# A change to a kernel

A Trainium2 kernel in Tile. Each change is traced through the code before it is run; then its result is given, and at the end why.

## The inputs

From the reference program:

~~~python
D_MODEL = 1024
BATCH = 1
SEQ = 512
DEPTH = 1
DEC_BATCH = 8
DEC_SEQ = 4
PAST_LEN = 4096
PAGE_SIZE = 128
HG_HEADS = 4
HG_DK = 128
HG_DV = 128
HG_CHUNK = 64
MLA_HEADS = 4
QK_NOPE = 128
QK_ROPE = 64
V_DIM = 128
Q_LORA = 768
KV_LORA = 256
ROPE_THETA = 10000.0
Q_BLOCK = 128
D_FF = 2816
EPS = 1e-6
HG_KW = HG_HEADS * HG_DK
HG_WIDTH = HG_HEADS * HG_DV
MLA_WIDTH = MLA_HEADS * V_DIM
MIX_WIDTH = HG_WIDTH + MLA_WIDTH
IN_SIZES = (HG_KW, HG_KW, HG_WIDTH, HG_WIDTH, Q_LORA, KV_LORA, QK_ROPE)
IN_WIDTH = sum(IN_SIZES)
IN_OFFSETS = [int(v) for v in np.cumsum(IN_SIZES)[:-1]]
N_NORMS = 6
kernel_name = "hymba_hgrn2_mla_macaron_step"
_drawn_inputs = setup_inputs
def setup_inputs(seed: int = 0) -> dict:
    key = jax.random.key(seed)
    ks = jax.random.split(key, 20)
    n_pages = PAST_LEN // PAGE_SIZE
    n_used = DEC_BATCH * n_pages
    n_pool = (5 * n_used) // 4
    nrm = lambda k, shape, s: jax.random.normal(k, shape, dtype=jnp.float32) * s
    page_table = jax.random.permutation(ks[5], n_pool)[:n_used].reshape(DEC_BATCH, n_pages).astype(jnp.int32)
    return {
        "x_prompt": nrm(ks[0], (BATCH, SEQ, D_MODEL), 1.0),
        "x_sample": nrm(ks[1], (DEC_BATCH, DEC_SEQ, D_MODEL), 1.0),
        "cache_kv_latent": nrm(ks[2], (DEPTH, n_pool, PAGE_SIZE, KV_LORA), 1.0),
        "cache_k_rope": nrm(ks[3], (DEPTH, n_pool, PAGE_SIZE, QK_ROPE), 1.0),
        "state_hgrn": nrm(ks[4], (DEPTH, DEC_BATCH, HG_HEADS, HG_DK, HG_DV), 0.5),
        "page_table": page_table,
        "hgrn_lb_logits": nrm(ks[6], (DEPTH + 1, HG_KW), 0.5),
        "norm_g": 1.0 + nrm(ks[7], (DEPTH, N_NORMS, D_MODEL), 0.1),
        "w_ffn_gate": nrm(ks[8], (DEPTH, 2, D_MODEL, D_FF), D_MODEL ** -0.5),
        "w_ffn_up": nrm(ks[9], (DEPTH, 2, D_MODEL, D_FF), D_MODEL ** -0.5),
        "w_ffn_down": nrm(ks[10], (DEPTH, 2, D_FF, D_MODEL), D_FF ** -0.5),
        "w_in": nrm(ks[11], (DEPTH, D_MODEL, IN_WIDTH), D_MODEL ** -0.5),
        "q_norm_g": 1.0 + nrm(ks[12], (DEPTH, Q_LORA), 0.1),
        "w_q_up": nrm(ks[13], (DEPTH, Q_LORA, MLA_HEADS, QK_NOPE + QK_ROPE), Q_LORA ** -0.5),
        "kv_norm_g": 1.0 + nrm(ks[14], (DEPTH, KV_LORA), 0.1),
        "w_kv_up": nrm(ks[15], (DEPTH, KV_LORA, MLA_HEADS, QK_NOPE + V_DIM), KV_LORA ** -0.5),
        "hg_norm_g": 1.0 + nrm(ks[16], (DEPTH, HG_DV), 0.1),
        "w_out": nrm(ks[17], (DEPTH, MIX_WIDTH, D_MODEL), MIX_WIDTH ** -0.5),
    }
def setup_inputs(seed=0):
    import zlib
    import numpy as np
    out = dict(_drawn_inputs(seed))
    spreads = {}
    factors = {'cache_k_rope': 3.51, 'q_norm_g': 3.498}
    for name, (base, spread) in spreads.items():
        noise = np.random.default_rng([zlib.crc32(name.encode()), seed]).standard_normal(out[name].shape)
        drawn = base * np.exp(spread * noise) if base else spread * noise
        out[name] = __import__('jax').numpy.asarray(drawn.astype(out[name].dtype))
    for name, factor in factors.items():
        out[name] = (out[name] * factor).astype(out[name].dtype)
    return out
~~~

## The kernel

This version passes the check below. Parts that the changes do not touch are left out, as marked.

~~~python
import numpy as np
from contextlib import ExitStack, contextmanager
import concourse.bass as bass
import concourse.tile as tile
from concourse import mybir
from concourse._compat import with_exitstack
F32 = mybir.dt.float32
F32R = mybir.dt.float32r
BF16 = mybir.dt.bfloat16
I32 = mybir.dt.int32
U8 = mybir.dt.uint8
AF = mybir.ActivationFunctionType
ALU = mybir.AluOpType
AX = mybir.AxisListType
P = 128
D = 1024
KD = D // P
TP = 512
NB = 8
NT = 4
TS = NB * NT
T = TP + TS
HS = (256, T - 256)
HM = max(HS)
DFF = 2816
NF = DFF // P
FCH = (((0, 8), (8, 7), (15, 7)), ((0, 6), (6, 6), (12, 5), (17, 5)))
NH = 4
R = 256
RD = 64
QL = 768
KQ = QL // P
PAST = 4096
PAGE = 128
NPG = PAST // PAGE
ROWS = 8
NBLK = PAST * NB // (P * ROWS)
EPS = 1e-6
SCALE = 1.0 / float(np.sqrt(192.0))
NEG = -1e30
STAG = 3
PTB, PEB, QNB = 2, 2, 1
QB, DRATE = 1, 0.9
KHB, CHB, STB = 2, 2, 1
NAT_D, NAT_N = 8, 8
POOL_D, POOL_M, POOL_N = 4, 4, 4
LEVELS = (64, 32, 16, 8, 4, 2, 1)
C_ID, C_COS, C_SIN, C_RST, C_CAUS, C_NEW, C_VB, C_P8 = np.cumsum([0, 128, T, T, T, 128, TS, NB]).tolist()
C_W = C_P8 + 1
V_QG, V_KVG, V_HGG, V_LB = 48, 54, 56, 57
V_N = 65
def _constants():
# ... lines 53 to 55 left out
    pos = np.concatenate([np.arange(TP), PAST + np.tile(np.arange(NT), NB)]).astype(np.float32)
# ... lines 57 to 83 left out
):
    nc = tc.nc
    sb = ctx.enter_context(tc.tile_pool(name="sb", bufs=1))
    act = ctx.enter_context(tc.tile_pool(name="act", bufs=1))
    pp = ctx.enter_context(tc.tile_pool(name="pp", bufs=1, space=bass.MemoryType.PSUM))
    dr = ctx.enter_context(tc.tile_pool(name="dr", bufs=1, space=bass.MemoryType.DRAM))
    cur = [sb]
    def table(name):
        tc.keep_in_program_order(nc.scalar.preload_act_table_set(name))
    halves = (slice(0, HS[0]), slice(HS[0], T))
    BOTH = (0, 1)
    def mk(shape, dt, tag, bufs=1, pool=None):
        return (pool or cur[-1]).tile(shape, dt, name=tag, tag=tag, bufs=bufs)
    @contextmanager
    def scope(name):
        with tc.tile_pool(name=name, bufs=1) as p_:
            cur.append(p_)
            yield p_
            cur.pop()
    def ps(name, tag="ps"):
        return pp.tile([P, 512], F32, name=name, tag=tag, bufs=4)
    def f32(ap):
        return ap.bitcast(F32)
    def actslot(name, x, dt=F32, shape=None):
        return mk(shape or [P, KD, HS[x]], dt, name + "ab"[x], pool=act)
    ident = mk([P, P], F32, "ident")
    nc.scalar.dma_start(ident, cf[:, C_ID : C_ID + P])
    h = [actslot("h", x) for x in BOTH]
    def hslices(lo, n):
        out = []
        for x in BOTH:
            o = halves[x].start
            a, b = max(lo, o), min(lo + n, halves[x].stop)
            if a < b:
                out.append((x, slice(a - o, b - o), slice(a - lo, b - lo)))
        return out
# ... lines 120 to 131 left out
    ones = mk([P, P], F32, "ones")
# ... lines 133 to 139 left out
    lb = mk([P, NH], F32, "lb")
    lb1 = mk([P, NH], F32, "lb1")
# ... lines 142 to 146 left out
    with scope("cst"):
# ... lines 148 to 162 left out
        nc.vector.tensor_scalar(out=lb1, in0=lb, scalar1=-0.5, scalar2=0.5, op0=ALU.mult, op1=ALU.add)
        nc.vector.tensor_tensor(lb, lb, lb1, op=ALU.add)
# ... lines 165 to 179 left out
        nc.gpsimd.tensor_copy(msk, mskf)
    def gcol(j):
        return gv[:, j : j + 1]
    def split(hi, lo, src):
        nc.scalar.copy(hi, src)
        nc.vector.tensor_tensor(lo, src, f32(hi), op=ALU.subtract)
    def tmp(tag, n, bufs=2, pool=sb):
        return mk([P, HM], F32, tag, bufs, pool=pool)[:, :n]
    def sumsq(srcs):
        n = srcs[0].shape[-1]
        acc = tmp("ssq", n)
        for k, s in enumerate(srcs):
            if k == 0:
                nc.scalar.activation(acc, s, AF.Square)
            else:
                q = tmp("sq1", n)
                nc.scalar.activation(q, s, AF.Square)
                nc.vector.tensor_tensor(acc, acc, q, op=ALU.add)
        return allsum(acc)
    def allsum(acc):
        pr = ps("pr")
        n = acc.shape[-1]
        nc.tensor.matmul(pr[:, :n], ones, acc, start=True, stop=True)
        return pr[:, :n]
    def rstd(out, ss, n, r=None):
        t = tmp("rs_t", out.shape[-1])
        if r is None:
            nc.scalar.activation(t, ss, AF.Ln, scale=1.0 / n, bias=epst)
            nc.scalar.activation(out, t, AF.Exp, scale=-0.5)
        else:
            nc.vector.tensor_tensor(t, r, r, op=ALU.mult)
            nc.vector.scalar_tensor_tensor(t, ss, 1.0 / n, t, op0=ALU.mult, op1=ALU.mult)
            nc.scalar.activation(t, t, AF.Ln, scale=1.0, bias=epst)
            nc.scalar.activation(t, t, AF.Exp, scale=-0.5)
            nc.vector.tensor_tensor(out, t, r, op=ALU.mult)
    def scaled_split(hi, lo, src, g):
        nc.scalar.mul(hi, src, g)
        nc.vector.scalar_tensor_tensor(lo, src, g, f32(hi), op0=ALU.mult, op1=ALU.subtract)
    def make_u(norm, x):
        h_ = actslot("uh", x, F32R)
        l_ = actslot("ul", x, F32R)
        r = tmp("rn" + "ab"[x], HS[x], 1)
        for k in range(KD):
            scaled_split(h_[:, k], l_[:, k], h[x][:, k], gcol(norm * 8 + k))
        rstd(r, sumsq([h[x][:, k] for k in range(KD)]), D)
        return h_, l_, r
    wcnt = [0, 0]
    def weight(srcs, kt, bufs=0):
        w = mk([P, 8, P], F32, "wraw", 3, pool=sb)
        if bufs:
            wh = mk([P, 8, P], F32R, "whx", bufs)
            wl = mk([P, 8, P], F32R, "wlx", bufs)
        else:
            wh = mk([P, 8, P], F32R, "wh", 2, pool=sb)
            wl = mk([P, 8, P], F32R, "wl", 2, pool=sb)
        n = P // len(srcs)
        for i, s in enumerate(srcs):
            nc.sync.dma_start(w[:, :kt, i * n : (i + 1) * n], s)
        wcnt[0] += 1
        nc.scalar.copy(wh[:, :kt], w[:, :kt])
        eng = nc.gpsimd if wcnt[1] and wcnt[0] % POOL_D < wcnt[1] else nc.vector
        eng.tensor_tensor(wl[:, :kt], w[:, :kt], f32(wh[:, :kt]), op=ALU.subtract)
        return wh, wl, kt
    def mm3(out, pairs):
        n = 0
        last = 3 * len(pairs) - 1
        for (ah, al), (bh, bl) in pairs:
            for a, b in ((ah, bh), (ah, bl), (al, bh)):
                nc.tensor.matmul(out, a, b, start=n == 0, stop=n == last)
                n += 1
    def gemm(wt, act_):
        wh, wl, kt = wt
        acc = ps("acc", "acc")
        n = act_[0].shape[-1]
        mm3(acc[:, :n], [((wh[:, k], wl[:, k]), (act_[0][:, k], act_[1][:, k])) for k in range(kt)])
        return acc[:, :n]
    def wcols(w, k0, kt, c0, n=P):
        return w[k0 * P : (k0 + kt) * P, c0 : c0 + n].rearrange("(k p) f -> p k f", p=P)
    def scale_sq(acc, mT, d, g, norm):
        q = acc if d == 0 else tmp("sq1", acc.shape[-1])
        nc.scalar.activation(q, mT[:, d], AF.Square)
        if d:
            nc.vector.tensor_tensor(acc, acc, q, op=ALU.add)
        nc.scalar.mul(mT[:, d], mT[:, d], g[:, norm * 8 + d : norm * 8 + d + 1])
    def post(x, mT, acc, r):
        s = tmp("s_post", HS[x])
        rstd(s, allsum(acc), D, r)
        for k in range(0, KD, 2):
            ks = slice(k, k + 2)
            nc.vector.tensor_tensor(mT[:, ks], mT[:, ks], s[:, None, :].broadcast_to([P, 2, HS[x]]), op=ALU.mult)
            nc.vector.tensor_tensor(h[x][:, ks], h[x][:, ks], mT[:, ks], op=ALU.add)
    def ffn(i, n_pre, n_post, xs):
        u = {x: make_u(n_pre, x) for x in xs}
        r2 = {}
        for x in xs:
            r2[x] = tmp("rh" + "ab"[x], HS[x], 1, cur[-1])
            nc.vector.tensor_scalar_mul(r2[x], u[x][2], 0.5)
        mT = {x: actslot("m", x) for x in xs}
        for c, (f0, nf) in enumerate(FCH[i]):
            hh = {x: mk([P, FCH[i][0][1], HS[x]], F32R, "hh" + "ab"[x]) for x in xs}
            hl = {x: mk([P, FCH[i][0][1], HS[x]], F32R, "hl" + "ab"[x]) for x in xs}
            for j in range(nf):
                f = f0 + j
                wg_ = weight([wcols(w_g[i], 0, KD, f * P)], KD)
                ga = {x: gemm(wg_, u[x]) for x in xs}
                wu_ = weight([wcols(w_u[i], 0, KD, f * P)], KD)
                up = {x: gemm(wu_, u[x]) for x in xs}
                for x in xs:
                    s = tmp("sil", HS[x], 3, cur[-1])
                    t = tmp("sit", HS[x], 2, cur[-1])
                    nc.vector.tensor_tensor(s, ga[x], r2[x], op=ALU.mult)
                    nc.scalar.activation(t, s, AF.Tanh)
                    nc.vector.scalar_tensor_tensor(s, t, 1.0, s, op0=ALU.add, op1=ALU.mult)
                    nc.vector.tensor_tensor(s, s, up[x], op=ALU.mult)
                    split(hh[x][:, j], hl[x][:, j], s)
                yield
            last = c == len(FCH[i]) - 1
            if last:
                table("natural_log_exp_and_others")
                sacc = {x: tmp("ssm" + "ab"[x], HS[x], 1, cur[-1]) for x in xs}
            groups = [(d,) for d in range(KD)] if not last or len(xs) == 1 else [(d,) for d in range(KD - STAG)] + [tuple(range(KD - STAG, KD))]
            for grp in groups:
                wts = {d: weight([wcols(w_d[i], f0, nf, d * P)], nf, bufs=STAG if len(grp) > 1 else 0) for d in grp}
                for x in xs:
                    for d in grp:
                        acc = gemm(wts[d], (hh[x], hl[x]))
                        if c == 0:
                            nc.scalar.copy(mT[x][:, d], acc)
                        else:
                            nc.vector.tensor_tensor(mT[x][:, d], mT[x][:, d], acc, op=ALU.add)
                        if last:
                            scale_sq(sacc[x], mT[x], d, gq, n_post)
                yield
        for x in xs:
            post(x, mT[x], sacc[x], u[x][2])
    with scope("ffn0"):
        for _ in ffn(0, 0, 1, BOTH):
            pass
    wcnt[1] = POOL_M
    U = [make_u(2, x) for x in BOTH]
    hsp = [dr.tile([P, KD, HS[x]], F32, name="hsp%d" % x, tag="hsp%d" % x) for x in BOTH]
    for x in BOTH:
        nc.sync.dma_start(hsp[x], h[x])
    oT = [actslot("m", x) for x in BOTH]
    def unspill(x):
        h[x] = actslot("h", x)
        nc.sync.dma_start(h[x], hsp[x])
    dK = ctx.enter_context(tc.tile_pool(name="dk", bufs=1))
    qsT = mk([P, 3, NB, NT, NH], F32, "qsT", pool=dK)
    kss = mk([P, 3, TS], F32, "kss", pool=dK)
    cns = mk([TS, R], F32, "cns", pool=dK)
    q2 = qsT.rearrange("p j b t h -> p j (b t h)")
    def project(x):
        unspill(x)
        oh = actslot("uh", x, F32R)
        ol = actslot("ul", x, F32R)
        for k in range(KD):
            split(oh[:, k], ol[:, k], oT[x][:, k])
        mT = actslot("m", x)
        sacc = tmp("ssp", HS[x], 1, dK)
        for d in range(KD):
            acc = gemm(weight([wcols(w_o, 0, KD, d * P)], KD), (oh, ol))
            nc.scalar.copy(mT[:, d], acc)
            scale_sq(sacc, mT, d, gv, 3)
            yield
        post(x, mT, sacc, None)
    def store(x):
        for i in range(5):
            n = P if i < 4 else TS
            for x_, src, dst in hslices(i * P, n):
                if x_ != x:
                    continue
                m = src.stop - src.start
                yt = mk([P, D], F32, "yt", 2)
                for q in range(2):
                    py = ps("py")
                    for k in range(4):
                        nc.tensor.transpose(py[:m, k * P : (k + 1) * P], h[x][:, 4 * q + k, src], ident)
                    nc.scalar.copy(yt[:m, q * 512 : (q + 1) * 512], py[:m])
                nc.sync.dma_start(y_p[i * P + dst.start : i * P + dst.stop, :] if i < 4 else y_s, yt[:m])
    with scope("mix"):
        Kh = mk([P, 3, T], F32R, "ha", pool=act)
        Kl = mk([P, 3, T], F32R, "hb", pool=act)
# ... lines 363 to 365 left out
        Cnh = mk([P, 4, R], F32R, "Cnh")
        Cnl = mk([P, 4, R], F32R, "Cnl")
        qh = [mk([P, KQ, HS[x]], F32R, "qh%d" % x) for x in BOTH]
        ql = [mk([P, KQ, HS[x]], F32R, "ql%d" % x) for x in BOTH]
        s_q = [mk([P, HS[x]], F32, "s_q%d" % x) for x in BOTH]
        def zgemm(srcs):
            w = weight(srcs, KD)
            return [gemm(w, U[x]) for x in BOTH]
        def rope(dst, src):
            sw = mk([P, T], F32, "rp_sw")
            for a in range(4):
                b = a ^ 1
                nc.scalar.copy(sw[32 * a : 32 * a + 32], src[32 * b : 32 * b + 32])
            nc.vector.tensor_tensor(sw, sw, sinT, op=ALU.mult)
            nc.vector.tensor_tensor(dst, src, cosT, op=ALU.mult)
            nc.vector.tensor_tensor(dst, dst, sw, op=ALU.add)
        with scope("kv"):
            zc = mk([P, 2, T], F32, "zc")
            s_kv = mk([P, T], F32, "s_kv")
            for j in range(2):
                a = zgemm([wcols(w_in, 0, KD, 2816 + j * P)])
                for x, hs in enumerate(halves):
                    nc.scalar.copy(zc[:, j, hs], a[x])
            a = zgemm([wcols(w_in, 0, KD, 3072, RD)] * 2)
            krz = mk([P, T], F32, "krz")
            krT = mk([P, T], F32, "krT")
            for x, hs in enumerate(halves):
                nc.vector.tensor_tensor(krz[:, hs], a[x], U[x][2], op=ALU.mult)
            ssqa = [mk([P, HS[x]], F32, "ssqq%d" % x) for x in BOTH]
            def cq(j):
                a = zgemm([wcols(w_in, 0, KD, 2048 + j * P)])
                for x in BOTH:
                    scaled_split(qh[x][:, j], ql[x][:, j], a[x], gcol(V_QG + j))
                    q = tmp("sq1", HS[x])
                    nc.scalar.activation(ssqa[x] if j == 0 else q, a[x], AF.Square)
                    if j:
                        nc.vector.tensor_tensor(ssqa[x], ssqa[x], q, op=ALU.add)
            for j in range(3):
                cq(j)
            for x, hs in enumerate(halves):
                rstd(s_kv[:, hs], sumsq([zc[:, j, hs] for j in range(2)]), R, U[x][2])
            ckT = mk([P, 2, T], F32, "ckT")
            for j in range(2):
                nc.vector.scalar_tensor_tensor(ckT[:, j], zc[:, j], gcol(V_KVG + j), s_kv, op0=ALU.mult, op1=ALU.mult)
                split(Kh[:, j], Kl[:, j], ckT[:, j])
            rope(krT, krz)
            split(Kh[:, 2], Kl[:, 2], krT)
            for j in range(3, KQ):
                cq(j)
            for x in BOTH:
                rstd(s_q[x], allsum(ssqa[x]), QL, U[x][2])
            for i in range(5):
                n = P if i < 4 else TS
                po = ps("po")
                for j, (s, m) in enumerate(((ckT[:, 0], P), (ckT[:, 1], P), (krT[0:RD], RD))):
                    nc.tensor.transpose(po[:n, j * P : j * P + m], s[:, i * P : i * P + n], ident[:m, :m])
                cn = mk([P, R + RD], F32, "cn", 2)
                nc.scalar.copy(cn[:n], po[:n, : R + RD])
                if i < 4:
                    split(Cnh[:, i], Cnl[:, i], cn[:, :R])
                else:
                    nc.vector.tensor_copy(cns, cn[:n, :R])
                dst = (ckv_p[i * P : (i + 1) * P], kr_p[i * P : (i + 1) * P]) if i < 4 else (ckv_s, kr_s)
                nc.sync.dma_start(dst[0], cn[:n, :R])
                nc.sync.dma_start(dst[1], cn[:n, R:])
            for j in range(2):
                nc.vector.tensor_copy(kss[:, j], ckT[:, j, TP:])
            nc.vector.tensor_copy(kss[0:RD, 2], krT[0:RD, TP:])
        def hgrn(hd):
            def zcol(z, off):
                a = zgemm([wcols(w_in, 0, KD, off + hd * P)])
                for x, hs in enumerate(halves):
                    nc.vector.tensor_tensor(z[:, hs], a[x], U[x][2], op=ALU.mult)
# ... lines 439 to 441 left out
            nc.scalar.activation(sg, q, AF.Tanh, scale=0.5)
            nc.vector.scalar_tensor_tensor(q, sg, 1.0, q, op0=ALU.add, op1=ALU.mult)
# ... lines 444 to 447 left out
            nc.scalar.activation(f, k, AF.Tanh, scale=0.5)
            nc.vector.tensor_scalar(out=f, in0=f, scalar1=lb1[:, hd : hd + 1], scalar2=lb[:, hd : hd + 1], op0=ALU.mult, op1=ALU.add)
            nc.vector.tensor_scalar(out=k, in0=f, scalar1=-0.5, scalar2=0.5, op0=ALU.mult, op1=ALU.add)
# ... lines 451 to 466 left out
            nc.scalar.activation(sg, gt, AF.Tanh, scale=0.5)
            nc.vector.scalar_tensor_tensor(gt, sg, 1.0, gt, op0=ALU.add, op1=ALU.mult)
            A = mk([P, 4, P], F32, "g_A")
# ... lines 470 to 472 left out
            for l, m in enumerate(LEVELS + (0,)):
                if m:
                    n = (T if m <= 2 else TP) // (2 * m)
                    E = mk([P, T], F32, "g_E", 2)
                    X = mk([P, T], F32, "g_X", 2)
                    def v4(t):
                        return t[:, : n * 2 * m].rearrange("p (n t m) -> p n t m", t=2, m=m)
# ... lines 480 to 505 left out
            nc.vector.scalar_tensor_tensor(k, k, 2.0, kd, op0=ALU.mult, op1=ALU.mult)
# ... lines 507 to 515 left out
            nc.vector.tensor_scalar_mul(q, q, 0.5)
# ... lines 517 to 520 left out
            S = None
            for c in range(4):
# ... lines 523 to 533 left out
                S = S2
# ... lines 535 to 554 left out
        with scope("hg"):
# ... lines 556 to 559 left out
            hgc = mk([P, 1], F32, "hgc")
            nc.vector.tensor_scalar_mul(hgc, gcol(V_HGG), 0.5)
            for hd in range(NH):
                hgrn(hd)
        with scope("at2"):
# ... lines 565 to 568 left out
            wkv = actslot("uh", 1, F32, [P, 2, 1024])
            nc.sync.dma_start(wkv, w_kv.rearrange("(k p) f -> p k f", p=P))
            for g in range(2):
                pu = ps("pu")
                for i in range(2):
                    for j in range(2):
                        nc.tensor.transpose(pu[:, (2 * i + j) * P : (2 * i + j + 1) * P], wkv[:, j, (2 * g + i) * 256 : (2 * g + i) * 256 + P], ident)
                split(ukh[:, 2 * g : 2 * g + 2, :], ukl[:, 2 * g : 2 * g + 2, :], pu.rearrange("p (h r) -> p h r", h=2))
            wv = wkv.rearrange("p k (h c) -> p k h c", h=NH)[:, :, :, P:]
            for j in range(2):
                split(uvh[:, j], uvl[:, j], wv[:, j])
# ... lines 580 to 582 left out
            Q = [(qh[x], ql[x]) for x in BOTH]
            with scope("rp"):
# ... lines 585 to 595 left out
            att = ExitStack()
            att.enter_context(scope("at3"))
            qlt = {}
            def prep(hd, x):
                w = weight([wq[:, :, hd, :P]], KQ)
                a = gemm(w, Q[x])
                n = HS[x]
                qn = tmp("qn", n, 1, cur[-1])
                qnh = mk([P, HM], F32R, "qnh", QNB)[:, :n]
                qnl = mk([P, HM], F32R, "qnl", QNB)[:, :n]
                nc.vector.tensor_tensor(qn, a, s_q[x], op=ALU.mult)
                split(qnh, qnl, qn)
                if hd % 2 == 0:
                    qlt[x, hd // 2] = actslot(("ul", "uh")[hd // 2], 1, F32R, [P, 2, 2, 2, n])
                qlr = qlt[x, hd // 2][:, hd % 2]
                for j in range(2):
                    a = ps("acc", "acc")
                    js = slice(j * P, (j + 1) * P)
                    mm3(a[:, :n], [((ukh[:, hd, js], ukl[:, hd, js]), (qnh, qnl))])
                    split(qlr[:, 0, j], qlr[:, 1, j], a[:, :n])
                    if x == 1:
                        nc.scalar.copy(qsT[:, j, :, :, hd], a[:, n - TS : n].rearrange("p (b t) -> p b t", b=NB))
            def soft(hd, x):
# ... lines 619 to 623 left out
                for qt in (q0, q0 + 1):
                    qs = slice(qt * P, (qt + 1) * P)
                    ls = slice((qt - q0) * P, (qt - q0 + 1) * P)
                    N = (qt + 1) * P
# ... lines 628 to 640 left out
                for qt in (q0, q0 + 1):
                    N = (qt + 1) * P
# ... lines 643 to 679 left out
            def flush():
                for g in pend:
                    next(g, None)
                pend.clear()
            def attend(hd, x, mid=None):
                sv = soft(hd, x)
                if mid:
                    mid()
                flush()
                v = value(hd, x, sv)
                next(v)
                pend.append(v)
# ... lines 692 to 697 left out
            for hd in range(NH):
                attend(hd, 1, (lambda: prep(hd + 2, 1)) if hd < 2 else None)
                for _ in range(2):
                    next(pj, None)
            flush()
            for _ in pj:
                pass
            att.close()
    with scope("dec"):
# ... lines 707 to 713 left out
        def decode_prep():
            for j in range(10):
                for g in range(4):
                    src = q2[(j % 4) * 32 : (j % 4) * 32 + 32, j // 4]
                    if g % 2:
                        nc.scalar.copy(qrep[g * 32 : g * 32 + 32, j], src)
                    else:
                        nc.vector.tensor_copy(qrep[g * 32 : g * 32 + 32, j], src)
# ... lines 722 to 750 left out
        slots = ("uhb", "ulb", "hb")
        def decode():
            for b in range(NB):
# ... lines 754 to 758 left out
                for i in range(2):
# ... lines 760 to 814 left out
                    for c in range(16):
                        if c % 2 == 0:
                            ch = mk([P, 2, R], F32R, "ch", CHB)
                            cl = mk([P, 2, R], F32R, "cl", CHB)
# ... lines 819 to 856 left out
        wcnt[1] = POOL_N
        decode_prep()
        decode_new()
        ga, gb = decode(), ffn(1, 4, 5, (0,))
# ... lines 861 to 869 left out
        for _ in ga:
            pass
        decode_end()
        gp = project(1)
        while gp or gb:
            if gb and next(gb, gb) is gb:
                gb = None
            if gp and next(gp, gp) is gp:
                gp = None
    wcnt[1] = 0
    with scope("fin"):
        store(0)
        for _ in ffn(1, 4, 5, (1,)):
            pass
        store(1)
_OUTS = [
# ... lines 886 to 911 left out
def kernel(**inputs):
# ... lines 913 to 917 left out
    args = [nc.dram_tensor(n, a.shape, mybir.dt.from_np(a.dtype), kind="ExternalInput").ap() for n, a in arrays.items()]
    for i, (shape, _) in enumerate(_OUTS):
        args.append(nc.dram_tensor(f"out_{i}", shape, F32, kind="ExternalOutput").ap())
# ... lines 921 to 925 left out
~~~

## The check

Each version is built for the chip and then run in the instruction-level simulator with its race detector on. The run must end, and the outputs must be finite and agree with the reference within bounds. A version can fail by a data race, a semaphore race, a deadlock, NaN or inf, wrong values, a read of memory that it has not written, or a refusal by the build. The simulator fills memory that was never written with NaN and refuses most reads of bytes that still belong to an earlier tile. Tile gives a tile its slot at its first write; tiles of one tag take their slots in the order in which the code first writes them, while other ready work may be reordered; a deadlock over slots is found when the kernel is built. The race detector takes semaphore waits and drains, with what follows from them, as order. Queue order serves between TensorE's matmuls and transposes, except in the row-tile case below; on another engine it does not order a compute instruction's write after an earlier compute instruction's read, whatever the distance. It also counts as data races, when nothing orders them, two engines on one PSUM bank and 32-partition quadrant, reads included; two matmuls from different row tiles of one tiling mode into one bank and quadrant; and two Pool instructions in which different Q7 cores both read or both write the same 16 partitions, the cores being counted from each operand's start partition. A wait on an engine's compute instruction covers its earlier compute instructions. Most reads of SBUF or PSUM bytes last written under another tensor's name are refused, padding included.

## Change 1, to the kernel above

~~~diff
--- before.py
+++ after.py
@@ -38,12 +38,15 @@
 EPS = 1e-6
 SCALE = 1.0 / float(np.sqrt(192.0))
 NEG = -1e30
-STAG = 3
+STAG = 4
+JOBS = (0, 1, 2, 6, 7, 8, 3, 4, 5)
+CQ, NST = (0, 0, 0, 0, 2), 5
+FILL = (3, 0, 8)
 PTB, PEB, QNB = 2, 2, 1
-QB, DRATE = 1, 0.9
-KHB, CHB, STB = 2, 2, 1
+QB, DRATE = 1, 0.8
+KHB, STB = 2, 1
 NAT_D, NAT_N = 8, 8
-POOL_D, POOL_M, POOL_N = 4, 4, 4
+POOL_D, POOL_M, POOL_N, POOL_E = 4, 4, 4, 0
 LEVELS = (64, 32, 16, 8, 4, 2, 1)
 C_ID, C_COS, C_SIN, C_RST, C_CAUS, C_NEW, C_VB, C_P8 = np.cumsum([0, 128, T, T, T, 128, TS, NB]).tolist()
 C_W = C_P8 + 1
@@ -96,7 +99,7 @@
         return (pool or cur[-1]).tile(shape, dt, name=tag, tag=tag, bufs=bufs)
     @contextmanager
     def scope(name):
-        with tc.tile_pool(name=name, bufs=1) as p_:
+        with tc.tile_pool(name=name, bufs=1, reuse_waits="tile") as p_:
             cur.append(p_)
             yield p_
             cur.pop()
@@ -160,8 +163,7 @@
         nc.vector.tensor_tensor(lbm, lbe[:, :NH], lbe[:, NH:], op=ALU.add)
         nc.vector.reciprocal(lbm, lbm)
         nc.vector.tensor_tensor(lb, lbe[:, :NH], lbm, op=ALU.mult)
-        nc.vector.tensor_scalar(out=lb1, in0=lb, scalar1=-0.5, scalar2=0.5, op0=ALU.mult, op1=ALU.add)
-        nc.vector.tensor_tensor(lb, lb, lb1, op=ALU.add)
+        nc.vector.tensor_scalar(out=lb1, in0=lb, scalar1=-1.0, scalar2=1.0, op0=ALU.mult, op1=ALU.add)
         pt_sb = mk([P, NBLK], I32, "pt_sb")
         nc.scalar.dma_start(pt_sb, ptl)
         p8 = mk([P, 1], F32, "p8")
@@ -227,8 +229,8 @@
     def weight(srcs, kt, bufs=0):
         w = mk([P, 8, P], F32, "wraw", 3, pool=sb)
         if bufs:
-            wh = mk([P, 8, P], F32R, "whx", bufs)
-            wl = mk([P, 8, P], F32R, "wlx", bufs)
+            wh = mk([P, 8, P], F32R, "whx", STAG, pool=st)
+            wl = mk([P, 8, P], F32R, "wlx", STAG, pool=st)
         else:
             wh = mk([P, 8, P], F32R, "wh", 2, pool=sb)
             wl = mk([P, 8, P], F32R, "wl", 2, pool=sb)
@@ -264,20 +266,25 @@
     def post(x, mT, acc, r):
         s = tmp("s_post", HS[x])
         rstd(s, allsum(acc), D, r)
+        yield
         for k in range(0, KD, 2):
             ks = slice(k, k + 2)
             nc.vector.tensor_tensor(mT[:, ks], mT[:, ks], s[:, None, :].broadcast_to([P, 2, HS[x]]), op=ALU.mult)
             nc.vector.tensor_tensor(h[x][:, ks], h[x][:, ks], mT[:, ks], op=ALU.add)
-    def ffn(i, n_pre, n_post, xs):
+    def ffn(i, n_pre, n_post, xs, after=None):
+        pool = cur[-1]
+        yield
         u = {x: make_u(n_pre, x) for x in xs}
         r2 = {}
         for x in xs:
-            r2[x] = tmp("rh" + "ab"[x], HS[x], 1, cur[-1])
+            r2[x] = tmp("rh" + "ab"[x], HS[x], 1, pool)
             nc.vector.tensor_scalar_mul(r2[x], u[x][2], 0.5)
+        yield
         mT = {x: actslot("m", x) for x in xs}
+        ends = []
         for c, (f0, nf) in enumerate(FCH[i]):
-            hh = {x: mk([P, FCH[i][0][1], HS[x]], F32R, "hh" + "ab"[x]) for x in xs}
-            hl = {x: mk([P, FCH[i][0][1], HS[x]], F32R, "hl" + "ab"[x]) for x in xs}
+            hh = {x: mk([P, FCH[i][0][1], HS[x]], F32R, "hh" + "ab"[x], pool=pool) for x in xs}
+            hl = {x: mk([P, FCH[i][0][1], HS[x]], F32R, "hl" + "ab"[x], pool=pool) for x in xs}
             for j in range(nf):
                 f = f0 + j
                 wg_ = weight([wcols(w_g[i], 0, KD, f * P)], KD)
@@ -285,8 +292,8 @@
                 wu_ = weight([wcols(w_u[i], 0, KD, f * P)], KD)
                 up = {x: gemm(wu_, u[x]) for x in xs}
                 for x in xs:
-                    s = tmp("sil", HS[x], 3, cur[-1])
-                    t = tmp("sit", HS[x], 2, cur[-1])
+                    s = tmp("sil", HS[x], 3, pool)
+                    t = tmp("sit", HS[x], 2, pool)
                     nc.vector.tensor_tensor(s, ga[x], r2[x], op=ALU.mult)
                     nc.scalar.activation(t, s, AF.Tanh)
                     nc.vector.scalar_tensor_tensor(s, t, 1.0, s, op0=ALU.add, op1=ALU.mult)
@@ -296,10 +303,10 @@
             last = c == len(FCH[i]) - 1
             if last:
                 table("natural_log_exp_and_others")
-                sacc = {x: tmp("ssm" + "ab"[x], HS[x], 1, cur[-1]) for x in xs}
+                sacc = {x: tmp("ssm" + "ab"[x], HS[x], 1, pool) for x in xs}
             groups = [(d,) for d in range(KD)] if not last or len(xs) == 1 else [(d,) for d in range(KD - STAG)] + [tuple(range(KD - STAG, KD))]
             for grp in groups:
-                wts = {d: weight([wcols(w_d[i], f0, nf, d * P)], nf, bufs=STAG if len(grp) > 1 else 0) for d in grp}
+                wts = {d: weight([wcols(w_d[i], f0, nf, d * P)], nf, bufs=len(grp) > 1) for d in grp}
                 for x in xs:
                     for d in grp:
                         acc = gemm(wts[d], (hh[x], hl[x]))
@@ -309,20 +316,28 @@
                             nc.vector.tensor_tensor(mT[x][:, d], mT[x][:, d], acc, op=ALU.add)
                         if last:
                             scale_sq(sacc[x], mT[x], d, gq, n_post)
+                    if last and grp is groups[-1]:
+                        ends.append((x, post(x, mT[x], sacc[x], u[x][2])))
+                        next(ends[-1][1])
                 yield
-        for x in xs:
-            post(x, mT[x], sacc[x], u[x][2])
+        for x, p in ends:
+            next(p, None)
+            if after:
+                after(x)
+    stg = ExitStack()
+    st = stg.enter_context(tc.tile_pool(name="st", bufs=1, side="right", reuse_waits="tile"))
     with scope("ffn0"):
-        for _ in ffn(0, 0, 1, BOTH):
+        U = [None, None]
+        hsp = [dr.tile([P, KD, HS[x]], F32, name="hsp%d" % x, tag="hsp%d" % x) for x in BOTH]
+        def pre_mix(x):
+            nc.sync.dma_start(hsp[x], h[x])
+            U[x] = make_u(2, x)
+        for _ in ffn(0, 0, 1, BOTH, pre_mix):
             pass
     wcnt[1] = POOL_M
-    U = [make_u(2, x) for x in BOTH]
-    hsp = [dr.tile([P, KD, HS[x]], F32, name="hsp%d" % x, tag="hsp%d" % x) for x in BOTH]
-    for x in BOTH:
-        nc.sync.dma_start(hsp[x], h[x])
     oT = [actslot("m", x) for x in BOTH]
     def unspill(x):
-        h[x] = actslot("h", x)
+        h[x] = mk([P, KD, HS[x]], F32, ("q0", "hb")[x], pool=act)
         nc.sync.dma_start(h[x], hsp[x])
     dK = ctx.enter_context(tc.tile_pool(name="dk", bufs=1))
     qsT = mk([P, 3, NB, NT, NH], F32, "qsT", pool=dK)
@@ -335,6 +350,7 @@
         ol = actslot("ul", x, F32R)
         for k in range(KD):
             split(oh[:, k], ol[:, k], oT[x][:, k])
+        yield
         mT = actslot("m", x)
         sacc = tmp("ssp", HS[x], 1, dK)
         for d in range(KD):
@@ -342,7 +358,7 @@
             nc.scalar.copy(mT[:, d], acc)
             scale_sq(sacc, mT, d, gv, 3)
             yield
-        post(x, mT, sacc, None)
+        yield from post(x, mT, sacc, None)
     def store(x):
         for i in range(5):
             n = P if i < 4 else TS
@@ -359,18 +375,46 @@
                 nc.sync.dma_start(y_p[i * P + dst.start : i * P + dst.stop, :] if i < 4 else y_s, yt[:m])
     with scope("mix"):
         Kh = mk([P, 3, T], F32R, "ha", pool=act)
-        Kl = mk([P, 3, T], F32R, "hb", pool=act)
+        zkv = mk([P, 3, T], F32, "hb", pool=act)
+        zc, krz = zkv[:, :2], zkv[:, 2]
         trig = mk([P, 2, T], F32, "trig")
         nc.scalar.dma_start(trig, cf[:, C_COS : C_COS + 2 * T].rearrange("p (i t) -> p i t", i=2))
         cosT, sinT = trig[:, 0], trig[:, 1]
         Cnh = mk([P, 4, R], F32R, "Cnh")
         Cnl = mk([P, 4, R], F32R, "Cnl")
-        qh = [mk([P, KQ, HS[x]], F32R, "qh%d" % x) for x in BOTH]
-        ql = [mk([P, KQ, HS[x]], F32R, "ql%d" % x) for x in BOTH]
+        q0 = mk([P, 2, KQ, HS[0]], F32R, "q0", pool=act)
+        q1 = mk([P, 2, KQ, HS[1]], F32R, "q1")
+        qh, ql = (q0[:, 0], q1[:, 0]), (q0[:, 1], q1[:, 1])
         s_q = [mk([P, HS[x]], F32, "s_q%d" % x) for x in BOTH]
         def zgemm(srcs):
             w = weight(srcs, KD)
             return [gemm(w, U[x]) for x in BOTH]
+        def cq(j, a, x):
+            scaled_split(qh[x][:, j], ql[x][:, j], a, gcol(V_QG + j))
+            q = tmp("sq1", HS[x])
+            nc.scalar.activation(s_q[x] if j == 0 else q, a, AF.Square)
+            if j:
+                nc.vector.tensor_tensor(s_q[x], s_q[x], q, op=ALU.add)
+        def kvz(j, a, x):
+            nc.scalar.copy(zkv[:, j, halves[x]], a)
+        def job(i):
+            if i < KQ:
+                return [wcols(w_in, 0, KD, 2048 + i * P)], cq, i
+            i -= KQ
+            if i < 2:
+                return [wcols(w_in, 0, KD, 2816 + i * P)], kvz, i
+            return [wcols(w_in, 0, KD, 3072, RD)] * 2, kvz, i
+        jobs = iter(JOBS)
+        def more(n):
+            for i in [i for _, i in zip(range(n), jobs)]:
+                srcs, ev, j = job(i)
+                for x, a in enumerate(zgemm(srcs)):
+                    ev(j, a, x)
+        first = [(weight(srcs, KD, True), ev, j) for srcs, ev, j in (job(next(jobs)) for _ in range(NST))]
+        for x in BOTH:
+            for w, ev, j in first:
+                ev(j, gemm(w, U[x]), x)
+        stg.close()
         def rope(dst, src):
             sw = mk([P, T], F32, "rp_sw")
             for a in range(4):
@@ -379,58 +423,10 @@
             nc.vector.tensor_tensor(sw, sw, sinT, op=ALU.mult)
             nc.vector.tensor_tensor(dst, src, cosT, op=ALU.mult)
             nc.vector.tensor_tensor(dst, dst, sw, op=ALU.add)
-        with scope("kv"):
-            zc = mk([P, 2, T], F32, "zc")
-            s_kv = mk([P, T], F32, "s_kv")
-            for j in range(2):
-                a = zgemm([wcols(w_in, 0, KD, 2816 + j * P)])
-                for x, hs in enumerate(halves):
-                    nc.scalar.copy(zc[:, j, hs], a[x])
-            a = zgemm([wcols(w_in, 0, KD, 3072, RD)] * 2)
-            krz = mk([P, T], F32, "krz")
-            krT = mk([P, T], F32, "krT")
-            for x, hs in enumerate(halves):
-                nc.vector.tensor_tensor(krz[:, hs], a[x], U[x][2], op=ALU.mult)
-            ssqa = [mk([P, HS[x]], F32, "ssqq%d" % x) for x in BOTH]
-            def cq(j):
-                a = zgemm([wcols(w_in, 0, KD, 2048 + j * P)])
-                for x in BOTH:
-                    scaled_split(qh[x][:, j], ql[x][:, j], a[x], gcol(V_QG + j))
-                    q = tmp("sq1", HS[x])
-                    nc.scalar.activation(ssqa[x] if j == 0 else q, a[x], AF.Square)
-                    if j:
-                        nc.vector.tensor_tensor(ssqa[x], ssqa[x], q, op=ALU.add)
-            for j in range(3):
-                cq(j)
-            for x, hs in enumerate(halves):
-                rstd(s_kv[:, hs], sumsq([zc[:, j, hs] for j in range(2)]), R, U[x][2])
-            ckT = mk([P, 2, T], F32, "ckT")
-            for j in range(2):
-                nc.vector.scalar_tensor_tensor(ckT[:, j], zc[:, j], gcol(V_KVG + j), s_kv, op0=ALU.mult, op1=ALU.mult)
-                split(Kh[:, j], Kl[:, j], ckT[:, j])
-            rope(krT, krz)
-            split(Kh[:, 2], Kl[:, 2], krT)
-            for j in range(3, KQ):
-                cq(j)
-            for x in BOTH:
-                rstd(s_q[x], allsum(ssqa[x]), QL, U[x][2])
-            for i in range(5):
-                n = P if i < 4 else TS
-                po = ps("po")
-                for j, (s, m) in enumerate(((ckT[:, 0], P), (ckT[:, 1], P), (krT[0:RD], RD))):
-                    nc.tensor.transpose(po[:n, j * P : j * P + m], s[:, i * P : i * P + n], ident[:m, :m])
-                cn = mk([P, R + RD], F32, "cn", 2)
-                nc.scalar.copy(cn[:n], po[:n, : R + RD])
-                if i < 4:
-                    split(Cnh[:, i], Cnl[:, i], cn[:, :R])
-                else:
-                    nc.vector.tensor_copy(cns, cn[:n, :R])
-                dst = (ckv_p[i * P : (i + 1) * P], kr_p[i * P : (i + 1) * P]) if i < 4 else (ckv_s, kr_s)
-                nc.sync.dma_start(dst[0], cn[:n, :R])
-                nc.sync.dma_start(dst[1], cn[:n, R:])
-            for j in range(2):
-                nc.vector.tensor_copy(kss[:, j], ckT[:, j, TP:])
-            nc.vector.tensor_copy(kss[0:RD, 2], krT[0:RD, TP:])
+        def sigmoid(out, z):
+            nc.scalar.activation(out, z, AF.Exp, scale=-1.0)
+            nc.scalar.activation(out, out, AF.Ln, bias=ones[:, :1])
+            nc.scalar.activation(out, out, AF.Exp, scale=-1.0)
         def hgrn(hd):
             def zcol(z, off):
                 a = zgemm([wcols(w_in, 0, KD, off + hd * P)])
@@ -439,15 +435,15 @@
             q = mk([P, T], F32, "g_q", 2)
             sg = mk([P, T], F32, "g_sg")
             zcol(q, 0)
-            nc.scalar.activation(sg, q, AF.Tanh, scale=0.5)
-            nc.vector.scalar_tensor_tensor(q, sg, 1.0, q, op0=ALU.add, op1=ALU.mult)
+            sigmoid(sg, q)
+            nc.vector.tensor_tensor(q, q, sg, op=ALU.mult)
             f = mk([P, T], F32, "g_f", 2)
             k = mk([P, T], F32, "g_k", 2)
             b = mk([P, T], F32, "g_b")
             zcol(k, 512)
-            nc.scalar.activation(f, k, AF.Tanh, scale=0.5)
+            sigmoid(f, k)
             nc.vector.tensor_scalar(out=f, in0=f, scalar1=lb1[:, hd : hd + 1], scalar2=lb[:, hd : hd + 1], op0=ALU.mult, op1=ALU.add)
-            nc.vector.tensor_scalar(out=k, in0=f, scalar1=-0.5, scalar2=0.5, op0=ALU.mult, op1=ALU.add)
+            nc.vector.tensor_scalar(out=k, in0=f, scalar1=-1.0, scalar2=1.0, op0=ALU.mult, op1=ALU.add)
             nc.scalar.activation(f, f, AF.Ln)
             nc.vector.tensor_tensor_scan(b, rst, f, 0.0, op0=ALU.mult, op1=ALU.add)
             v = mk([P, T], F32, "g_f", 2)
@@ -464,8 +460,8 @@
             gt = mk([P, T], F32, "g_g")
             zcol(gt, 1536)
             sg = mk([P, T], F32, "g_sg")
-            nc.scalar.activation(sg, gt, AF.Tanh, scale=0.5)
-            nc.vector.scalar_tensor_tensor(gt, sg, 1.0, gt, op0=ALU.add, op1=ALU.mult)
+            sigmoid(sg, gt)
+            nc.vector.tensor_tensor(gt, gt, sg, op=ALU.mult)
             A = mk([P, 4, P], F32, "g_A")
             As = mk([TS, TS], F32, "g_As")
             nc.gpsimd.memset(A, 0.0)
@@ -503,7 +499,7 @@
                 bv = b[:, lo : lo + n * m].rearrange("p (n m) -> p n m", m=m)
                 nc.vector.tensor_tensor(kd[:, lo : lo + n * m].rearrange("p (n m) -> p n m", m=m), bv[:, :, m - 1 : m].broadcast_to([P, n, m]), bv, op=ALU.subtract)
             nc.scalar.activation(kd, kd, AF.Exp)
-            nc.vector.scalar_tensor_tensor(k, k, 2.0, kd, op0=ALU.mult, op1=ALU.mult)
+            nc.vector.tensor_tensor(k, k, kd, op=ALU.mult)
             kn = mk([P, 4, P], F32, "g_kn")
             tp = ps("tp")
             for c in range(4):
@@ -513,7 +509,6 @@
             nc.tensor.transpose(tp[:TS, :P], k[:, TP:], ident)
             ks = mk([TS, P], F32, "g_ks")
             nc.scalar.copy(ks, tp[:TS, :P])
-            nc.vector.tensor_scalar_mul(q, q, 0.5)
             S0 = mk([P, NB, P], F32, "g_S0")
             nc.sync.dma_start(S0, state[:, hd].rearrange("b k v -> k b v"))
             ob = mk([P, T], F32, "g_o")
@@ -557,31 +552,48 @@
             nc.scalar.dma_start(rst, cf[:, C_RST : C_RST + T])
             vblk = mk([TS, NB], F32, "vblk")
             nc.scalar.dma_start(vblk, cf[:TS, C_VB : C_VB + NB])
-            hgc = mk([P, 1], F32, "hgc")
-            nc.vector.tensor_scalar_mul(hgc, gcol(V_HGG), 0.5)
+            hgc = gcol(V_HGG)
             for hd in range(NH):
                 hgrn(hd)
+                more(CQ[hd])
         with scope("at2"):
             uvr = mk([P, 2, 2, NH, P], F32R, "uvr")
             uvh, uvl = uvr[:, 0], uvr[:, 1]
             ukr = mk([P, 2, NH, R], F32R, "ukr")
             ukh, ukl = ukr[:, 0], ukr[:, 1]
-            wkv = actslot("uh", 1, F32, [P, 2, 1024])
-            nc.sync.dma_start(wkv, w_kv.rearrange("(k p) f -> p k f", p=P))
-            for g in range(2):
-                pu = ps("pu")
-                for i in range(2):
-                    for j in range(2):
-                        nc.tensor.transpose(pu[:, (2 * i + j) * P : (2 * i + j + 1) * P], wkv[:, j, (2 * g + i) * 256 : (2 * g + i) * 256 + P], ident)
-                split(ukh[:, 2 * g : 2 * g + 2, :], ukl[:, 2 * g : 2 * g + 2, :], pu.rearrange("p (h r) -> p h r", h=2))
-            wv = wkv.rearrange("p k (h c) -> p k h c", h=NH)[:, :, :, P:]
-            for j in range(2):
-                split(uvh[:, j], uvl[:, j], wv[:, j])
             qrh = mk([P, 2, T], F32R, "qrh")
             qrl = mk([P, 2, T], F32R, "qrl")
             wq = w_q.rearrange("(k p) (h c) -> p k h c", p=P, c=192)
             Q = [(qh[x], ql[x]) for x in BOTH]
-            with scope("rp"):
+            with scope("kv"):
+                wkv = mk([P, 2, 1024], F32, "wkv")
+                nc.sync.dma_start(wkv, w_kv.rearrange("(k p) f -> p k f", p=P))
+                more(CQ[4])
+                s_kv = mk([P, T], F32, "s_kv")
+                krT = mk([P, T], F32, "krT")
+                for x, hs in enumerate(halves):
+                    nc.vector.tensor_tensor(krz[:, hs], krz[:, hs], U[x][2], op=ALU.mult)
+                for x, hs in enumerate(halves):
+                    rstd(s_kv[:, hs], sumsq([zc[:, j, hs] for j in range(2)]), R, U[x][2])
+                rope(krT, krz)
+                ckT = mk([P, 2, T], F32, "ckT")
+                for j in range(2):
+                    nc.vector.scalar_tensor_tensor(ckT[:, j], zc[:, j], gcol(V_KVG + j), s_kv, op0=ALU.mult, op1=ALU.mult)
+                Kl = mk([P, 3, T], F32R, "hb", pool=act)
+                for j in range(3):
+                    split(Kh[:, j], Kl[:, j], ckT[:, j] if j < 2 else krT)
+                for g in range(2):
+                    pu = ps("pu")
+                    for i in range(2):
+                        for j in range(2):
+                            nc.tensor.transpose(pu[:, (2 * i + j) * P : (2 * i + j + 1) * P], wkv[:, j, (2 * g + i) * 256 : (2 * g + i) * 256 + P], ident)
+                    split(ukh[:, 2 * g : 2 * g + 2, :], ukl[:, 2 * g : 2 * g + 2, :], pu.rearrange("p (h r) -> p h r", h=2))
+                wv = wkv.rearrange("p k (h c) -> p k h c", h=NH)[:, :, :, P:]
+                for j in range(2):
+                    split(uvh[:, j], uvl[:, j], wv[:, j])
+                more(9)
+                for x in BOTH:
+                    rstd(s_q[x], allsum(s_q[x]), QL, U[x][2])
                 for g in range(2):
                     w = weight([wq[:, :, 2 * g + i, P:] for i in range(2)], KQ)
                     a = [gemm(w, Q[x]) for x in BOTH]
@@ -593,6 +605,23 @@
                     split(qrh[:, g], qrl[:, g], qr)
                     for i in range(2):
                         nc.scalar.copy(qsT[0:RD, 2, :, :, 2 * g + i], qr[i * RD : (i + 1) * RD, TP:].rearrange("p (b t) -> p b t", b=NB))
+                for i in range(5):
+                    n = P if i < 4 else TS
+                    po = ps("po")
+                    for j, (s, m) in enumerate(((ckT[:, 0], P), (ckT[:, 1], P), (krT[0:RD], RD))):
+                        nc.tensor.transpose(po[:n, j * P : j * P + m], s[:, i * P : i * P + n], ident[:m, :m])
+                    cn = mk([P, R + RD], F32, "cn", 2)
+                    nc.scalar.copy(cn[:n], po[:n, : R + RD])
+                    if i < 4:
+                        split(Cnh[:, i], Cnl[:, i], cn[:, :R])
+                    else:
+                        nc.vector.tensor_copy(cns, cn[:n, :R])
+                    dst = (ckv_p[i * P : (i + 1) * P], kr_p[i * P : (i + 1) * P]) if i < 4 else (ckv_s, kr_s)
+                    nc.sync.dma_start(dst[0], cn[:n, :R])
+                    nc.sync.dma_start(dst[1], cn[:n, R:])
+                for j in range(2):
+                    nc.vector.tensor_copy(kss[:, j], ckT[:, j, TP:])
+                nc.vector.tensor_copy(kss[0:RD, 2], krT[0:RD, TP:])
             att = ExitStack()
             att.enter_context(scope("at3"))
             qlt = {}
@@ -695,6 +724,7 @@
                 attend(hd, 0, (lambda: prep(hd - 2, 1)) if hd >= 2 else None)
             flush()
             pj = project(0)
+            next(pj)
             for hd in range(NH):
                 attend(hd, 1, (lambda: prep(hd + 2, 1)) if hd < 2 else None)
                 for _ in range(2):
@@ -703,6 +733,13 @@
             for _ in pj:
                 pass
             att.close()
+    def start(g):
+        next(g)
+        return g
+    ffa = ExitStack()
+    ffa.enter_context(scope("ffa"))
+    gb = ffn(1, 4, 5, (0,))
+    next(gb)
     with scope("dec"):
         o3 = mk([P, 3, 2, P], F32, "o3")
         L3 = mk([P, 3, P], F32, "L3")
@@ -711,6 +748,8 @@
         for q in qbd:
             nc.gpsimd.memset(f32(q), 0.0)
         qrep = mk([P, 10, P], F32, "qrep")
+        cbs = mk([P, 2, 2, 2, R], F32R, "cbs"), mk([P, 2, 2, 2, R], F32R, "hb", pool=act)
+        cbuf = [cbs[i % 2][:, i // 2] for i in range(4)]
         def decode_prep():
             for j in range(10):
                 for g in range(4):
@@ -748,7 +787,7 @@
             for j in range(2):
                 nc.tensor.matmul(o[:, j * P : (j + 1) * P], cns[:, j * P : (j + 1) * P], pnT, start=True, stop=True)
             nc.vector.tensor_copy(o3[:, 2], o.rearrange("p (j q) -> p j q", j=4)[:, :2])
-        slots = ("uhb", "ulb", "hb")
+        slots = ("uhb", "ulb", "ha")
         def decode():
             for b in range(NB):
                 q = qbd[b % QB]
@@ -814,8 +853,7 @@
                     o = ps("o")
                     for c in range(16):
                         if c % 2 == 0:
-                            ch = mk([P, 2, R], F32R, "ch", CHB)
-                            cl = mk([P, 2, R], F32R, "cl", CHB)
+                            ch, cl = (cbuf[(c // 2) % 4][:, i] for i in range(2))
                             split(ch, cl, craws[c // 8][:, c % 8 : c % 8 + 2])
                         last = c == 15
                         nc.tensor.matmul(o[:32, :R], pq[:, c], ch[:, c % 2], start=c == 0, stop=False, skip_group_check=True)
@@ -857,7 +895,7 @@
         wcnt[1] = POOL_N
         decode_prep()
         decode_new()
-        ga, gb = decode(), ffn(1, 4, 5, (0,))
+        ga = decode()
         na, nb = 4 * 16, int((22 + 32) * DRATE)
         ia = ib = 0
         while ia < na:
@@ -870,18 +908,30 @@
         for _ in ga:
             pass
         decode_end()
+    wcnt[1] = POOL_E
+    def tail_a():
+        yield from gb
+        store(0)
+    with scope("fin"):
+        gB = ffn(1, 4, 5, (1,))
+        next(gB)
+        ta = tail_a()
+        def fill(n):
+            for _ in range(n):
+                next(ta, None)
         gp = project(1)
-        while gp or gb:
-            if gb and next(gb, gb) is gb:
-                gb = None
-            if gp and next(gp, gp) is gp:
-                gp = None
-    wcnt[1] = 0
-    with scope("fin"):
-        store(0)
-        for _ in ffn(1, 4, 5, (1,)):
+        next(gp)
+        fill(FILL[0])
+        for _ in gp:
+            fill(FILL[1])
+        next(gB)
+        fill(FILL[2])
+        for _ in ta:
+            pass
+        for _ in gB:
             pass
         store(1)
+    ffa.close()
 _OUTS = [
     ((TP, D), (1, TP, D)), ((TS, D), (NB, NT, D)),
     ((TP, R), (1, 1, TP, R)), ((TP, RD), (1, 1, TP, RD)), ((NH, P, P), (1, 1, NH, P, P)),
~~~

### Trace

1. The diff in order.
   - Constants: `STAG` 3 to 4; new `JOBS`, `CQ`, `NST = 5`, `FILL`, `POOL_E`; `CHB` removed.
   - `scope` gains `reuse_waits="tile"`.
   - `lb1` becomes 1 - lb, and `lb` stays unshifted.
   - `weight`: `whx`/`wlx` move to pool `st` with `STAG` slots each.
   - `post` and `ffn` become staged generators with a fixed `pool` and an `after` hook.
   - New pool `st`; `hsp` and `U` are made inside ffn0; `unspill` uses act tags `q0` and `hb`.
   - mix: `zkv` in `hb`, `q0` in act, `q1`; jobs are split into a staged `first` batch and `more(n)`.
   - hgrn: sigmoid from Exp/Ln/Exp, with the factors 2 and 0.5 dropped.
   - kv work moves into at2 with its own `wkv` tile.
   - Decode: `cbuf` replaces `ch`/`cl`, and `slots` names `ha`.
   - Tail: `ffa`, `fin`, `tail_a`, `gB`.

2. ffn0 with `STAG = 4`. The last chunk has groups (0,), (1,), (2,), (3,), (4,5,6,7). The final group calls `weight(..., bufs=True)` four times, so `whx` and `wlx` receive exactly four tiles, one per slot. Then x=0 runs d=4..7 and x=1 runs d=4..7. All four weights are written before any is needed a second time, and four slots hold them. `wraw` has 3 slots, and each raw tile is freed by its own copy and subtraction, with no matmul involved. The staging closes here.

3. `post` and `pre_mix`. `next(ends[-1][1])` runs `rstd` for each x, so two `s_post` tiles live at once; `tmp` defaults to 2 slots. The old `u[x][2]` is read by that `rstd`, before `make_u(2, x)` first writes a new `rna` or `rnb`. The `uh`/`ul` tiles of ffn0 were last read in the gate and up GEMMs. h is stored to `hsp` after `post` updates it, with the dependency tracked by Tile. No loop over slots here.

4. The staged batch in mix. Lines: `first = [(weight(srcs, KD, True), ev, j) for ... in range(NST)]`, then `for x in BOTH: for w, ev, j in first: ev(j, gemm(w, U[x]), x)`. How many weights live together? `NST` is 5, from `CQ, NST = (0, 0, 0, 0, 2), 5`. The tag has `mk([P, 8, P], F32R, "whx", STAG, pool=st)`, with `STAG = 4`.
   - Weight 0 (job 0), weight 1 (job 1), weight 2 (job 2), weight 3 (job 6): each takes one of four slots once the ffn0 tiles are released.
   - Weight 4 (job 7): its first write is `nc.scalar.copy(wh[:, :kt], w[:, :kt])`. All four slots are held, so one of weights 0 to 3 must be released; the x=1 pass reaches weight 0 first.

5. When is weight 0 released? A release follows all accessors. Those are the 24 matmuls of `gemm(w0, U[0])` and the 24 of `gemm(w0, U[1])`. The second set belongs to the x=1 pass.

6. Could the scheduler simply run `gemm(w0, U[1])` early, since it reads neither weight 4 nor its result? It needs an accumulator from `ps("acc", "acc")`, a tag with 4 slots whose tiles are first written in code order. Counting from this batch, accumulators 0..4 belong to x=0 with weights 0..4, and accumulator 5 belongs to `gemm(w0, U[1])`. Accumulator 5 may be first written only after accumulator 4, which is written by `gemm(w4, U[0])`. That matmul reads weight 4.

7. The chain is therefore: weight 4 write waits for the release of weight 0; the release waits for `gemm(w0, U[1])`; that waits for accumulator 4 to be first written; that waits for the weight 4 write. This is a closed cycle.

8. Does anything else loosen it? `reuse_waits="tile"` on `st` may change how a reused slot is waited for, yet the bytes of weight 0 are still read by x=1 and cannot be given to weight 4. `side="right"` changes placement and adds no slot. The true value passed as `bufs` is not used as the count; the count is `STAG`. No fifth slot exists: `whx` is made only in `weight`. `wlx` has the same cycle independently. The finding stands.

9. Job bookkeeping: 9 jobs, 5 staged, `more(0)` four times, `more(2)` takes 3 and 8 in `JOBS` position order, namely jobs 8 and 3, and `more(9)` takes 4 and 5. Job 8 is the rope key column block, evicted to `zkv[:, 2]` before `krz` is scaled. All three columns of `zkv` have writers. For q, j=0 runs first and initialises `s_q`. Values close.

10. `hb` reuse: `zkv` is last read by `rope(krT, krz)` and the two `ckT` products, all ahead of the first write of `Kl`. `cbs[1]` takes `hb` after attention, and `unspill(1)` takes it after decode. That order has no loop in the printed lines; decode's body is partly left out.

11. `q0` reuse: `h[0]` is loaded at `next(pj)`, after the x=0 attention loop; later `prep(hd + 2, 1)` reads `Q[1]`, which is `q1`. It holds 8·256·4 = 8192 bytes against 12288 for q0, so the slot fits.

12. Arithmetic: f = lb + (1-lb)·sigmoid, k = 1-f, q and gate now unscaled by 2, with `hgc` unhalved. The old doubled q was halved later by the removed line; the old k was (1 - tanh-based f')/2 with its 2.0 factor. On the printed lines sigmoid is exp(-ln(1+exp(-z))), finite for ordinary z. Some level lines of hgrn are left out, so their factors are not checked.

13. Decode buffers: `cbuf[i][:, k]` is [P, 2, R], matching `craws[...][:, c % 8 : c % 8 + 2]`. Four pairs rotate inside two persistent tiles, and accesses are tracked. In the tail, `next(gB)` stops at the first bare yield, and `make_u(4, 1)` comes after `project(1)` ends. No fault there.

14. Weighing: the one fault found needs no particular timing. Five staged weights are requested from four slots, while every reader that would free the first stands behind the fifth in accumulator order. The forecast is that the build finds a deadlock over slots `whx`/`wlx` at the `first` batch. A space total cannot be formed from the printed lines.

Verdict before the run: it deadlocks (chance of passing: 4 in 100).

### Result

The version deadlocked.

~~~text
DeadlockException: Deadlock detected!
Tile whx_4667 (needed by I-4670, InstTensorCopy from kernel.py::241) is waiting for a slot of tag 'whx' (without tag= or offset=, a tile's tag is its name) of pool 'st' (bufs=4); all of that tag's slots are held by whx_4643, whx_4649, whx_4655, whx_4661.
Tile q0_7933 (needed by I-7934, InstDMACopy from kernel.py::341) is waiting for a slot of tag 'q0' (without tag= or offset=, a tile's tag is its name) of pool 'act' (bufs=1); all of that tag's slots are held by q0_4638.
Tile wh_5096 (needed by I-5099, InstTensorCopy from kernel.py::241) is waiting for a slot of tag 'wh' (without tag= or offset=, a tile's tag is its name) of pool 'sb' (bufs=2); all of that tag's slots are held by wh_4965, wh_5030.
Tile wraw_5431 (needed by I-5434, InstDMACopy from kernel.py::239) is waiting for a slot of tag 'wraw' (without tag= or offset=, a tile's tag is its name) of pool 'sb' (bufs=3); all of that tag's slots are held by wraw_4666, wraw_5095, wraw_5165.
If the tiles on a line above must be live at the same time, raise bufs= for their tag or give some of them another tag.
  line 971, in kernel: with _tile.TileContext(nc) as tc:
~~~

## Trying a fix

Steps 4 to 7 already found this fault. `whx_4667` is the fifth staged weight; `whx_4643`, `whx_4649`, `whx_4655` and `whx_4661` hold the four slots of tag `whx` in pool `st`. The `q0`, `wh` and `wraw` lines name later tiles. A repair must match `NST` to `STAG`; lowering `NST` costs no space.

~~~diff
--- before.py
+++ after.py
@@ -41,5 +41,5 @@
 STAG = 4
 JOBS = (0, 1, 2, 6, 7, 8, 3, 4, 5)
-CQ, NST = (0, 0, 0, 0, 2), 5
+CQ, NST = (0, 0, 0, 0, 2), 4
 FILL = (3, 0, 8)
 PTB, PEB, QNB = 2, 2, 1
~~~

Four staged weights fill four slots, so accumulators 0 to 3 can be written and the x=1 pass then releases each weight. Jobs 0, 1, 2 and 6 are staged; `more(2)` takes 7 and 8, still before `krz` and `zc` are read, and `more(9)` takes 3, 4 and 5. No space is added. The remaining risk is a second slot or space fault in the tail or in lines left out, judged small. Chance of passing: 85 in 100.

The patched version passed the check.

The run confirms that four staged weights in four slots clear the build and that the rest of the change passes the check; the patched version was not run on a chip. It is a cure. "A repair must match `NST` to `STAG`" is too strict: with this loop over the halves and one accumulator tag, `NST` may not exceed `STAG`. Raising `STAG` to 5 would remove the same cycle at the cost of space, but no run tried it. The patch gives up the fifth staged weight, and job 7 moves to `more(2)`.

## Why change 1 failed

The rule that decides the case comes from the stated check: tiles of one tag are first written in code order. It holds for `whx` and for `acc` alike, so a matmul that first writes a later `acc` tile cannot pass a blocked accumulator, even when it is otherwise ready. Before the change there was no staged batch here: `zgemm` used each weight for both halves before the next was made.

On a chip. The build stops while the instructions are being ordered, so no program exists and nothing reaches a chip.

The trace in hindsight. Steps 4 to 7 decided it. Steps 4, 6 and 7 hold; step 5 needs a correction that leaves the cycle as it is.

Step 5, "Those are the 24 matmuls", is incomplete as a list of all accessors: the copy and the subtraction also access `whx`. `mm3` reads the `whx` tile in 16 matmuls per half and the `wlx` tile in 8; 24 is the pair.

Step 14, "every reader that would free the first stands behind the fifth", holds only for the x=1 readers, whose end the release still awaits. The x=0 readers, 24 of the 48 matmuls of the pair, stand ahead of it.

Step 8 left the effect of `reuse_waits` open and took `side` to change placement and add no slot, and steps 10 and 12 touch left-out lines. The failing run's message shows four slots of `whx` in pool `st`, so `side` added no slot; it settled none of the rest. The patched version passed with all of those lines in place, so its outputs agree with the reference; no run tested any of them alone.

To carry over. When weights are staged ahead of a loop that visits every weight once per half, compare the number staged with the slots of their tag, and follow the accumulator tag's first-write order to see whether the oldest weight can be released before the newest is written.
